# A change to a kernel

A Trainium2 kernel in raw Bass. Each change is traced through the code before it is run; then its result is given, and at the end why.

## The inputs

From the reference program:

~~~python
D_MODEL = 1024
BATCH = 1
SEQ = 4096
DEPTH = 1
DEC_BATCH = 8
DEC_SEQ = 1
PAST_LEN = 1024
PAGE_SIZE = 128
HEAD_DIM = 64
N_FOX_HEADS = 6
W_FOX = N_FOX_HEADS * HEAD_DIM
SSM_GROUP = 16
N_SSM_GROUPS = 24
W_SSM = N_SSM_GROUPS * SSM_GROUP
SSM_STATE = 64
N_MEM_HEADS = 4
W_MEM = N_MEM_HEADS * HEAD_DIM
N_MEM = 256
W_MIX = W_FOX + W_SSM + W_MEM
IN_SIZES = (W_FOX, W_FOX, W_FOX, N_FOX_HEADS, W_FOX, W_SSM, W_SSM, W_MEM, W_MEM)
D_IN = sum(IN_SIZES)
Q_BLOCK = 128
RMS_EPS = 1e-6
POOL_NUM = 5
POOL_DEN = 4
DT_MIN = 1e-3
DT_MAX = 1e-1
FORGET_BIAS_INIT = 2.0
kernel_name = 'hymba_fox_s5_memory_decoder_step'
~~~

The reference program's inputs, by name, type and shape:

~~~text
x_prompt: float32 [1, 4096, 1024]
x_sample: float32 [8, 1, 1024]
mem_prompt: float32 [1, 256, 1024]
cache_k: float32 [1, 80, 128, 6, 64]
cache_v: float32 [1, 80, 128, 6, 64]
cache_logf: float32 [1, 80, 128, 6]
state_ssm: float32 [1, 8, 24, 64, 2]
cache_mem_k: float32 [1, 8, 256, 4, 64]
cache_mem_v: float32 [1, 8, 256, 4, 64]
page_table: int32 [8, 8]
g_norm: float32 [1, 1024]
w_in: float32 [1, 1024, 2822]
b_f: float32 [1, 6]
lam_re: float32 [1, 24, 64]
lam_im: float32 [1, 24, 64]
log_dt: float32 [1, 24]
b_re: float32 [1, 24, 64, 16]
b_im: float32 [1, 24, 64, 16]
c_re: float32 [1, 24, 16, 64]
c_im: float32 [1, 24, 16, 64]
d_skip: float32 [1, 24, 16]
w_glu: float32 [1, 384, 384]
b_glu: float32 [1, 384]
g_mem: float32 [1, 1024]
w_mem_kv: float32 [1, 1024, 512]
w_out: float32 [1, 1024, 1024]
g_final: float32 [1024]
~~~

## The kernel

This version passes the check below. Parts that the changes do not touch are left out, as marked.

~~~python
from contextlib import ExitStack
import concourse.bass as bass
from concourse import mybir
F32 = mybir.dt.float32
F32R = mybir.dt.float32r
BF16 = mybir.dt.bfloat16
I32 = mybir.dt.int32
ALU = mybir.AluOpType
ACT = mybir.ActivationFunctionType
AX = mybir.AxisListType
P = 128
D = 1024
T = 4096
HD = 64
NF, WF = 6, 384
# ... lines 16 to 27 left out
def at(per, i, n):
    return per * (i + 1) + n
# ... lines 30 to 71 left out
class SsmConstants:
    NTG, NRG = 2, 4
# ... lines 74 to 258 left out
    def turn_tables(self, c, g0):
        M, A_, S_ = ALU.mult, ALU.add, ALU.subtract
        pool, tt, done, m_ = self.pool, self.tt, self.done, self.NTG
        gs = slice(g0, g0 + m_)
        uc, us = self.uc[:, gs], self.us[:, gs]
        pool.wait_ge(self.stored, 16 * self.n_stored)
        gp = self.part[:, 0:m_ * O_R].rearrange("p (g w) -> p g w", w=O_R)
        tmp = self.tmp[:, 0:m_ * NCH // 2].rearrange("p (g w) -> p g w", g=m_)
# ... lines 267 to 269 left out
        for j in range(self.ND):
            m = 1 << j
            sh = [P, m_, m]
# ... lines 273 to 281 left out
    def state_tables(self, c, g0):
        M, A_, S_ = ALU.mult, ALU.add, ALU.subtract
        pool, tt, done, m_ = self.pool, self.tt, self.done, self.NRG
        gs = slice(g0, g0 + m_)
# ... lines 286 to 290 left out
        sc = [P, m_, GC]
        b16 = self.tmp[:, 0:m_ * GC].rearrange("p (g c) -> p g c", c=GC)
# ... lines 293 to 318 left out
def project_prompt(nc, c, x_prompt, w_in, g_norm, k_out, v_out, ssm_c, a, o, past):
    TB = 512
# ... lines 321 to 705 left out
                        act.wait_ge(f_stored[slot], at(FPER, tb, 16 * (fm // FS)))
                        out, r0 = fstage[:, slot, :], m * P
                        if name == "u":
                            act.activation(out.rearrange("p (t n) -> p t n", n=NCB), bank[:].rearrange("p (n t) -> p t n", t=STEP),
                                           ACT.Copy).then_inc(evac_done, 1)
                            act.wait_ge(evac_done, at(NO, tb, n + 1))
                            act.dma_start(c.u_ft[r0:r0 + P, :, bass.ds(tb * NCB, NCB)], out.rearrange("p (t n) -> p t n", n=NCB)
                                          ).then_inc(f_stored[slot], 16)
                        else:
                            dram, row, scale = dest[name]
                            act.activation(out, bank[:], ACT.Silu if scale is None else ACT.Copy,
                                           scale=1.0 if scale is None else scale).then_inc(evac_done, 1)
                            act.wait_ge(evac_done, at(NO, tb, n + 1))
                            act.dma_start(dram[row + r0:row + r0 + P, bass.ds(tb * TB, TB)], out).then_inc(f_stored[slot], 16)
                        fm += 1
                    if n in turn_after and not last:
                        high(tb + 1, 1 - j, turn_after[n])
                    if last and m == (0 if si else 1):
                        act.wait_ge(sx_proj, si + 1)
                        if si:
                            act.wait_ge(sx_sum, 2 * si)
                        for r in range(SXQ):
                            act.activation(zq[:, r, 0:w], c.bank[si % 2][32 * r:32 * r + 8, 0:w], ACT.Copy).then_inc(sx_evac, 1)
                        act.wait_ge(sx_sum, 2 * (si + 1))
                        if name == "v":
                            act.activation(c.flogit[0:8, T // P, :], zst[:, si % 2, WF:WF + NF], ACT.Copy).then_inc(f_new, 1)
                        act.dma_start(c.zs[:, c0:c0 + w], zst[:, si % 2, 0:w]).then_inc(z_stored[si % 2], 16)
                        if name in z_out:
                            act.dma_start(z_out[name].rearrange("l b o h d -> (l b o) (h d)"), zst[:, si % 2, 0:WF]
                                          ).then_inc(z_stored[si % 2], 16)
                    if last and n + 1 == seg_end[NSEG - 3]:
                        act.wait_ge(f_dve, 3)
                        act.activation(fez, fza, ACT.Exp).then_inc(f_act, 1)
                        act.wait_ge(f_act, 1)
                        act.activation(fsp, fez, ACT.Ln, bias=1.0).then_inc(f_act, 1)
            blocks(act, body)
            for j in range(2):
                act.wait_ge(z_stored[j], z_at[NSEG - 2 + j])
            for sem_ in f_stored:
                act.wait_ge(sem_, at(FPER, NTB, 0))
            for sem_ in t_stored:
                act.wait_ge(sem_, at(TPER, NTB, 0))
def fox_prompt(nc, c, k_out, v_out):
    NB = T // 512
    NT = T // P
    KG = 4
    NG = NT // KG
    LASTB = NB - 1
    QS = 4
    SB, XB, NPRE, TB, OB, DB = 2, 2, 3, 5, 6, 7
    PS = 2 * KG
    HQ = 256
    k_h = k_out.rearrange("l o (t p) h d -> (l o h) p t d", p=P)
    v_h = v_out.rearrange("l o (g t p) h d -> (l o h) g p t d", p=P, t=KG)
    q_h = c.q_t.rearrange("(h d) t -> h d t", d=HD)
    g_h = c.gate_t.rearrange("(h d) t -> h d t", d=HD)
    m_h = c.mix_t.rearrange("(h d) t -> h d t", d=HD)
    c_h = c.negc_rows.rearrange("h (o t) -> h o t", o=1)
    pre = [(b, r, ch, 512 if ch < b else (r + 1) * P) for b in range(NB) for r in range(4) for ch in range(b + 1)]
    pre_end = [4 * (b + 1) * (b + 2) // 2 for b in range(NB)]
    NPR = len(pre)
    steps = [(b, r) for b in range(NB) for r in range(b + 1)]
    NST = len(steps)
    NMN = KG * NST
    begins = [steps.index((b, 0)) for b in range(NB)]
    ends = [steps.index((b, b)) for b in range(NB)]
    def q_from(s, i):
        b, r = steps[s]
        return i * P if r == b else 0
    COUNTS = {s: n for s, n in zip(range(1, 26), (5, 5, 6) + (5,) * 4 + (5, 5, 5, 5, 4) + (5, 5, 5, 5, 4, 4) + (5, 5, 5, 5, 4, 4, 4))}
    NEXT = {30: 4, 31: 4, 32: 4, 33: 5, 34: 5, 35: 2}
    first, at_ = {}, pre_end[2]
    for st_, n_ in COUNTS.items():
        first[st_] = (0, at_, at_ + n_)
        at_ += n_
    assert at_ == NPR
    at_ = 0
    for st_, n_ in NEXT.items():
        first[st_] = (1, at_, at_ + n_)
        at_ += n_
# ... lines 786 to 807 stand in the diff
    TURN = {29 + g: g for g in range(6)}
    FOLD = {(ends[b] + 3) % NST: b for b in range(NB)}
    FINISH = {(ends[b] + 4) % NST: b for b in range(NB)}
    COPY = {(ends[b] + 2) % NST: b for b in range(NB)}
    GS = 4
    groups = [list(range(begins[b] + r, min(begins[b] + r + GS, ends[b] + 1))) for b in range(NB) for r in range(0, b + 1, GS)]
    NGR = len(groups)
    group_of = {st: n for n, g_ in enumerate(groups) for st in g_}
    last_group = [group_of[ends[b]] for b in range(NB)]
    TOTAL = {(g_[-1] + 2) % NST: n for n, g_ in enumerate(groups)}
    NPS = 12
    with ExitStack() as s:
        def sb(name, shape, dt=F32):
            return s.enter_context(nc.sbuf_tensor(name, shape, dt))
        def sem(name):
            return nc.alloc_semaphore(name)
        q2 = sb("q2", [P, 2, 512])
        qhi = sb("qhi", [P, QS, 512], F32R)
        qlo = sb("qlo", [HD + 2, QS, 512], F32R)
        qone = sb("qone", [HD + 2, QS, 512], F32R)
        ktok = sb("ktok", [P, NT, HD])
        khl = sb("khl", [P, NT, 2, HD])
        kst = sb("kst", [P, T], F32R)
        kone = sb("kone", [HD + 2, T], F32R)
        v = sb("v_tok", [P, NT, HD])
        gate = sb("gate_a", [P, NB, HQ])
        ncol = sb("ncol", [P, NT])
        p = sb("p", [P, PS, 512])
        pm = sb("pm", [P, 2, 4, NB])
        nm = sb("nm", [P, 2, 4])
        mrow = sb("mrow", [4, QS, P], F32R)
        ps = sb("p_pairs", [P, NPS, 512])
        osb, dsb = sb("o_parts", [P, 2, 512]), sb("d_parts", [P, 512])
        zero, sel, halves = sb("zero_w", [P, HD]), sb("sel_w", [P, HD]), sb("halves_w", [P, HD])
        rec = sb("rec", [P, HQ])
        on = sb("on", [P, HQ])
        og = sb("og", [P, 2, HQ])
        q_in = [sem("q_in0"), sem("q_in1")]
        g_in = [sem(f"g_in{b}") for b in range(NB)]
        k_in, ones_set, w_set = sem("k_in"), sem("ones_set"), sem("w_set")
        c_in, ncol_set, k_part, q_part = sem("c_in"), sem("ncol_set"), sem("k_part"), sem("q_part")
        PIECES = (0, 1, 3, NG)
        qone_set, k_first_in = sem("qone_set"), [sem(f"k_first_in{i}") for i in range(3)]
        v_in = [sem(f"v_in{g}") for g in range(NG)]
        q_ready, khl_done, ktr, kst_done, kone_done = (sem(n) for n in ("q_ready", "khl_done", "ktr", "kst_done", "kone_done"))
        pre_s, pre_max, nm_done, nm_tr, mrow_done = (sem(n) for n in ("pre_s", "pre_max", "nm_done", "nm_tr", "mrow_done"))
        m_in = [sem(f"m_in{j}") for j in range(QS)]
        sc, ex, pv = sem("scores"), sem("exp_done"), sem("pv_done")
        paired, totaled = sem("paired"), sem("totaled")
        o_copied, d_copied, folded = sem("o_copied"), sem("d_copied"), sem("folded")
        s_turn = sem("store_turn")
        o_rec, o_norm, o_gated = sem("o_rec"), sem("o_norm"), sem("o_gated")
        o_stored = [sem("o_stored0"), sem("o_stored1")]
        block = s.enter_context(nc.Block())
        def heads(engine, body):
            for h in range(NF):
                body(h, h == 0, h == NF - 1)
        @block.sync
        def _(sp):
            def load_q(h, b):
                sp.dma_start(q2[0:HD, b % 2, :], q_h[h, :, 512 * b:512 * (b + 1)]).then_inc(q_in[b % 2], 16)
                sp.dma_start(q2[HD:P, b % 2, :], q_h[h, :, 512 * b:512 * (b + 1)]).then_inc(q_in[b % 2], 16)
                for r in range(2):
                    t0 = 512 * b + HQ * r
                    sp.dma_start(gate[HD * r:HD * (r + 1), b, :], g_h[h, :, t0:t0 + HQ]).then_inc(g_in[b], 16)
            def load_q_after(h, b, nh, nb):
                sp.wait_ge(q_ready, 3 * (NB * h + b + 1))
                load_q(nh, nb)
            def load_c(h):
                if not (isinstance(h, int) and h == 0):
                    sp.wait_ge(pre_s, NPR * h)
                sp.dma_start(kone[HD + 1:HD + 2, :].bitcast(F32), c_h[h]).then_inc(c_in, 16)
            def load_v(h, g):
                sp.dma_start(v[:, KG * g:KG * (g + 1), :], v_h[h, g]).then_inc(v_in[g], 16)
            def m_row(h, b):
                sp.wait_ge(mrow_done, NB * h + b + 1)
                sp.dma_start(qlo[HD:HD + 1, b % QS, :].bitcast(F32), mrow[:, b % QS, :].bitcast(F32)).then_inc(m_in[b % QS], 16)
            def store(h, b, n):
                sp.wait_ge(o_gated, NB * h + n + 1)
# ... lines 887 to 891 left out
            def body(h, is_first, last):
                for st in range(NST):
# ... lines 894 to 912 left out
                        if b == LASTB:
                            if not is_first:
                                store(h, b, -1)
                        else:
                            store(h, b, b)
                    if not last and st == begins[LASTB] - 1:
                        load_c(h + 1)
                    if not last and st > begins[LASTB] + 1:
                        g = st - 1 - begins[LASTB]
                        sp.wait_ge(pv, at(NMN, h, KG * st - KG))
                        load_v(h + 1, g - 1)
                if not last:
                    sp.wait_ge(pv, at(NMN, h + 1, -KG))
                    load_v(h + 1, NG - 2)
                    m_row(h + 1, ROWS_END[NST - 1])
            def load_k_piece(i):
                t0, t1 = KG * PIECES[i], KG * PIECES[i + 1]
                sp.dma_start(ktok[:, t0:t1, :], k_h[0, :, t0:t1]).then_inc(k_first_in[i], 16)
            load_k_piece(0)
            load_q(0, 0)
            load_k_piece(1)
            load_c(0)
            load_q(0, 1)
            load_k_piece(2)
            for g in range(NG):
                load_v(0, g)
            load_q_after(0, 0, 0, 2)
            m_row(0, 0)
            load_q_after(0, 1, 0, 3)
            m_row(0, 1)
            m_row(0, 2)
            load_q_after(0, 2, 0, 4)
            load_q_after(0, 3, 0, 5)
            heads(sp, body)
            store(NF, LASTB, -1)
            for j in range(2):
                sp.wait_ge(o_stored[j], at(32 * NB // 2, NF, 0))
        @block.gpsimd
        def _(pool):
            pool.memset(kone[HD:HD + 1, :].bitcast(F32), 1.0).then_inc(ones_set, 1)
            pool.wait_ge(ones_set, 1)
            pool.tensor_copy(ncol[:], c.negc[:, 0, :]).then_inc(ncol_set, 1)
            pool.wait_ge(ncol_set, 1)
            pool.memset(zero[:], 0.0).then_inc(w_set, 1)
            pool.memset(sel[:], 0.0).then_inc(w_set, 1)
            pool.wait_ge(w_set, 2)
            for g in range(4):
                pool.memset(sel[32 * g:32 * g + 1, :], 1.0).then_inc(w_set, 1)
                pool.wait_ge(w_set, 3 + g)
            for r in range(2):
                pool.tensor_copy(halves[HD * r:HD * (r + 1), :], c.ident[HD * r:HD * (r + 1), HD * r:HD * (r + 1)]).then_inc(w_set, 1)
                pool.wait_ge(w_set, 7 + r)
        @block.vector
        def _(dve):
            dve.sem_inc(pre_max, 2 * NPR)
            dve.sem_inc(o_norm, NB)
            dve.sem_inc(paired, 2 * NST)
            for j in range(2):
                dve.sem_inc(o_stored[j], 32 * NB // 2)
            def split_k(h):
                dve.wait_ge(k_in, 16 * h)
                dve.tensor_copy(khl[:, :, 0, :].bitcast(F32R), ktok[:]).then_inc(khl_done, 1)
                dve.wait_ge(khl_done, 2 * h + 1)
                dve.tensor_tensor(khl[:, :, 1, :].bitcast(F32R), ktok[:], khl[:, :, 0, :], ALU.subtract).then_inc(khl_done, 1)
            def split_q(h, b):
                n, d = 3 * (NB * h + b), b % QS
                dve.wait_ge(q_in[b % 2], 32 * (NB // 2 * h + b // 2 + 1))
                dve.tensor_copy(qhi[:, d, :], q2[:, b % 2, :]).then_inc(q_ready, 1)
                dve.wait_ge(q_ready, n + 1)
                dve.tensor_copy(qone[0:HD, d, :], qhi[0:HD, d, :].bitcast(F32)).then_inc(q_ready, 1)
                dve.tensor_tensor(qlo[0:HD, d, :], q2[0:HD, b % 2, :], qhi[0:HD, d, :].bitcast(F32), ALU.subtract).then_inc(q_ready, 1)
            def k_one(h, g):
                dve.wait_ge(kst_done, NG * h + g + 1)
                dve.tensor_copy(ncol[:, KG * g:KG * (g + 1)], c.negc[:, h, KG * g:KG * (g + 1)]).then_inc(kone_done, 1)
                dve.tensor_copy(kone[0:HD, 512 * g:512 * (g + 1)], kst[0:HD, 512 * g:512 * (g + 1)].bitcast(F32)
                                ).then_inc(kone_done, 1)
            def maxima(h, n0, n1):
                for n in range(n0, n1):
                    b, r, ch, w = pre[n]
# ... lines 992 to 998 stand in the diff
                        dve.tensor_reduce(nm[:, b % 2, :], pm[:, b % 2, :, 0:b + 1], AX.X, ALU.max, negate=True
                                          ).then_inc(nm_done, 1)
            def row(h, b):
                dve.wait_ge(nm_tr, NB * h + b + 1)
                dve.tensor_copy(mrow[:, b % QS, :], c.bank[TB][0:4, 0:P]).then_inc(mrow_done, 1)
            def normalize(h, b):
                dve.wait_ge(folded, NB * h + b + 1)
                dve.reciprocal(rec[:], c.bank[TB][:, HQ:2 * HQ]).then_inc(o_rec, 1)
                dve.wait_ge(o_rec, NB * h + b + 1)
                dve.tensor_tensor(on[:], c.bank[TB][:, 0:HQ], rec[:], ALU.mult).then_inc(o_norm, 1)
            def gated(h, b, bb):
                dve.wait_ge(o_norm, at(NB, h, b + 1))
                dve.wait_ge(g_in[bb], 32 * (h + (1 if b >= 0 else 0)))
                dve.wait_ge(o_stored[bb % 2], at(32 * NB // 2, h, 32 * (b // 2)))
                dve.tensor_tensor(og[:, bb % 2, :], on[:], gate[:, bb, :], ALU.mult).then_inc(o_gated, 1)
            def pairs(h, st):
                used = group_of[st - NPS // 2] if st >= NPS // 2 else group_of[st - NPS // 2 + NST] - NGR
                for i in range(2):
                    n = KG * st + 2 * i
                    q0, q1 = q_from(st, 2 * i), q_from(st, 2 * i + 1)
                    out = ps[:, (2 * st + i) % NPS, :]
                    dve.wait_ge(ex, at(NMN, h, n + 2))
                    dve.wait_ge(totaled, at(4 * NGR, h, 4 * (used + 1)))
                    if q1 > q0:
                        dve.tensor_copy(out[:, q0:q1], p[:, n % PS, q0:q1])
                    dve.tensor_tensor(out[:, q1:512], p[:, n % PS, q1:512], p[:, (n + 1) % PS, q1:512], ALU.add).then_inc(paired, 1)
            def body(h, is_first, last):
                for st in range(NST):
                    if st == 0 and not is_first:
                        dve.wait_ge(sc, NMN * h)
                        split_q(h, 3)
                    b = FINISH.get(st)
                    if b == LASTB:
                        b = None if is_first else -1
                    if b is not None:
                        normalize(h, b)
                    ahead, n0, n1 = first.get(st, (0, 0, 0))
                    if last and ahead:
                        n1 = n0
                    head_ = h + ahead
                    maxima(head_, n0, min(n0 + 1, n1))
                    if b is not None:
                        gated(h, b, b % NB)
                    maxima(head_, n0 + 1, n1)
                    if st or not is_first:
                        pairs(h, st - 1)
                    if st in ROWS_MID:
                        row(h, ROWS_MID[st])
                    if st in SPLIT and not (last and SPLIT[st][0]):
                        up, qb = SPLIT[st]
                        dve.wait_ge(sc, NMN * h + KG * (ends[(qb - QS) % NB] + 1))
                        split_q(h + up, qb)
                    if not last:
                        if st == 27:
                            split_k(h + 1)
                        if st in TURN:
                            k_one(h + 1, TURN[st])
                        if st == NST - 1:
                            k_one(h + 1, NG - 2)
                            k_one(h + 1, NG - 1)
                        if st in ROWS_END:
                            row(h + 1, ROWS_END[st])
            def split_k_piece(i):
                t0, t1 = KG * PIECES[i], KG * PIECES[i + 1]
                dve.wait_ge(k_first_in[i], 16)
                dve.tensor_copy(khl[:, t0:t1, 0, :].bitcast(F32R), ktok[:, t0:t1]).then_inc(k_part, 1)
                dve.wait_ge(k_part, 2 * i + 1)
                ins = dve.tensor_tensor(khl[:, t0:t1, 1, :].bitcast(F32R), ktok[:, t0:t1], khl[:, t0:t1, 0, :], ALU.subtract)
                ins.then_inc(k_part, 1)
                if i + 2 == len(PIECES):
                    dve.wait_ge(k_part, 2 * i + 2)
                    dve.sem_inc(khl_done, 2)
            def low_q(b):
                dve.wait_ge(q_part, 2 * (b + 1))
                dve.tensor_tensor(qlo[0:HD, b, :], q2[0:HD, b % 2, :], qhi[0:HD, b, :].bitcast(F32), ALU.subtract).then_inc(q_ready, 3)
            dve.memset(qone[HD:HD + 2, :, :].bitcast(F32), 1.0).then_inc(qone_set, 1)
            dve.wait_ge(qone_set, 1)
            dve.memset(qone[HD:HD + 1, :, :].bitcast(F32), 0.0).then_inc(qone_set, 1)
            split_k_piece(0)
            low_q(0)
            split_k_piece(1)
            maxima(0, 0, pre_end[0])
            low_q(1)
            maxima(0, pre_end[0], pre_end[0] + 4)
            row(0, 0)
            split_k_piece(2)
            maxima(0, pre_end[0] + 4, pre_end[1])
            low_q(2)
            maxima(0, pre_end[1], pre_end[1] + 4)
            row(0, 1)
            maxima(0, pre_end[1] + 4, pre_end[2])
# ... lines 1090 to 1096 left out
        def _(act):
# ... lines 1098 to 1103 left out
            def copy_sums(h, b, st):
                act.wait_ge(pv, at(NMN, h, KG * (st - 1)))
# ... lines 1106 to 1108 left out
            def copy_totals(h, b):
                act.wait_ge(totaled, at(4 * NGR, h, 4 * (last_group[b] + 1) if b >= 0 else 0))
                if not (isinstance(h, int) and h == 0 and b == 0):
                    act.wait_ge(folded, NB * h + b)
                act.activation(dsb[:], c.bank[DB][:], ACT.Copy).then_inc(d_copied, 1)
            def body(h, is_first, last):
                for st, (b, r) in enumerate(steps):
                    for i in range(KG):
                        n = KG * st + i
                        if i == 0 and r == 0:
                            act.wait_ge(kone_done, 2 * (NG * h + b + 1))
                        if i == 0:
                            act.wait_ge(pv, at(NMN, h, KG * (st - 1)))
                            act.wait_ge(paired, at(2 * NST, h, 2 * (st - 1)))
                        act.wait_ge(sc, NMN * h + n + 1)
                        q0 = q_from(st, i)
                        act.activation(p[:, n % PS, q0:512], c.bank[score_bank[n]][:, q0:512], ACT.Exp,
                                       bias=ncol[:, KG * r + i:KG * r + i + 1]).then_inc(ex, 1)
                        if i == 1 and st in COPY:
                            if COPY[st] < LASTB:
                                copy_sums(h, COPY[st], st)
                            elif not is_first:
                                copy_sums(h, -1, st)
                        if i == 1 and st in FOLD:
                            if FOLD[st] < LASTB:
                                copy_totals(h, FOLD[st])
                            elif not is_first:
                                copy_totals(h, -1)
                        if i == 1 and st == NST - 1 and not last:
                            k_turned(h + 1, NG - 2)
                    if not last and st in TURN:
                        k_turned(h + 1, TURN[st])
                if not last:
                    k_turned(h + 1, NG - 1)
            def high_q(b):
                act.wait_ge(q_in[b % 2], 32 * (b // 2 + 1))
                act.activation(qhi[:, b, :], q2[:, b % 2, :], ACT.Copy).then_inc(q_part, 1)
                act.wait_ge(q_part, 2 * b + 1)
                if b == 0:
                    act.wait_ge(qone_set, 2)
                act.activation(qone[0:HD, b, :], qhi[0:HD, b, :].bitcast(F32), ACT.Copy).then_inc(q_part, 1)
            def k_first(g):
                src = c.bank[OB + g % 2]
                act.wait_ge(ktr, g + 1)
                act.activation(kst[:, 512 * g:512 * (g + 1)], src[:], ACT.Copy).then_inc(kst_done, 1)
                act.activation(kone[0:HD, 512 * g:512 * (g + 1)], src[0:HD, :], ACT.Copy).then_inc(kone_done, 2)
            high_q(0)
            k_first(0)
            high_q(1)
            k_first(1)
            k_first(2)
            high_q(2)
            k_first(3)
            high_q(3)
            for g in range(4, NG):
                k_first(g)
            act.wait_ge(ncol_set, 1)
            heads(act, body)
            copy_sums(NF, -1, 1)
            copy_totals(NF, -1)
        @block.tensor
        def _(pe):
            pe.sem_inc(pv, NMN)
            pe.sem_inc(totaled, 4 * NGR)
            def bank_t_free(h, use):
                kind, n = use
                if kind == "rows":
                    pe.wait_ge(mrow_done, NB * h + n + 1)
                elif kind == "keys":
                    pe.wait_ge(kst_done, NG * h + n + 1)
                else:
                    pe.wait_ge(o_norm, at(NB, h, n + 1))
            def turn_k(h, g):
                pe.wait_ge(khl_done, 2 * (h + 1))
                for t in range(KG):
                    tr = pe.transpose(c.bank[TB][:, t * P:(t + 1) * P],
                                      khl[:, KG * g + t, :, :].rearrange("p a d -> p (a d)"), c.ident[:])
                tr.then_inc(ktr, 1)
            def maxima_to_rows(h, b):
# ... lines 1188 to 1208 stand in the diff
                        mm = pe.matmul(bank[:, w - P:w], c.identb[:], c.mask_qk[:], start=False, stop=True,
                                       skip_group_check=True)
                    mm.then_inc(pre_s, 1)
            def sums(h, st):
                b, r = steps[st]
                n0 = KG * st
                if r == 0:
                    pe.wait_ge(o_copied, at(NB, h, b))
                if r == b:
                    pe.wait_ge(v_in[b], 16 * (h + (1 if st >= 0 else 0)))
                for i in range(KG):
                    pe.wait_ge(ex, at(NMN, h, n0 + i + 1))
                    q0 = q_from(st, i)
                    half = i % 2
                    rows = slice(HD * half, HD * (half + 1))
                    pe.matmul(c.bank[OB][rows, q0:512], v[:, KG * r + i, :], p[:, (n0 + i) % PS, q0:512],
                              start=(r == 0 and q0 == 0), stop=(r == b and i >= 2), skip_group_check=True).then_inc(pv, 1)
                    if b == 0 and i == 0:
                        pe.matmul(c.bank[OB][HD:P, :], zero[:], p[:, n0 % PS, :], start=True, stop=False, skip_group_check=True)
            def totals(h, gr):
                of_ = groups[gr]
                b, r = steps[of_[0]]
                shift = 0 if gr >= 0 else NST
                if r == 0:
                    pe.wait_ge(d_copied, at(NB, h, b if gr >= 0 else b - NB))
                pe.wait_ge(paired, at(2 * NST, h, 2 * (of_[-1] - shift + 1)))
                tiles = [(st - shift, i) for st in of_ for i in range(2)]
                if b < 2:
                    for k in range(1, 4):
                        pe.matmul(c.bank[DB][32 * k:32 * (k + 1), :], zero[:, 0:32], ps[:, 2 * tiles[0][0] % NPS, :], start=True, stop=False,
                                  skip_group_check=True, tile_position=(0, 32 * k))
                for k, (st, i) in enumerate(tiles):
                    q0, row = q_from(st, 2 * i), 32 * (k % 4)
                    mm = pe.matmul(c.bank[DB][row:row + 32, q0:512], c.ones[:, 0:32], ps[:, (2 * st + i) % NPS, q0:512],
                                   start=(r == 0 and k < 4 and (k == 0 or b >= 2)), stop=True, skip_group_check=True,
                                   tile_position=(0, row))
                mm.then_inc(totaled, 4)
            def fold(h, b):
                pe.wait_ge(o_copied, at(NB, h, b + 1))
                pe.wait_ge(d_copied, at(NB, h, b + 1))
                for w, x, t0 in ((halves, osb[:, b % 2], 0), (sel, dsb, HQ)):
                    for r in range(2):
                        mm = pe.matmul(c.bank[TB][HD * r:HD * (r + 1), t0:t0 + HQ], w[:], x[:, HQ * r:HQ * (r + 1)],
                                       start=True, stop=True, skip_group_check=True)
                mm.then_inc(folded, 1)
            def body(h, is_first, last):
                use = (h, ("rows", 2))
                for st, (b, r) in enumerate(steps):
                    if r == 0:
                        pe.wait_ge(m_in[b % QS], 16 * (NB // QS * h + b // QS + 1))
                    ahead, n0, n1 = first.get(st, (0, 0, 0))
                    if last and ahead:
                        n1 = n0
                    cut = cuts(n0, n1)
                    for i in range(KG):
                        n, j = KG * st + i, KG * r + i
                        q0 = q_from(st, i)
                        bank = c.bank[score_bank[n]]
                        bank_free(h, "score", n)
                        pe.matmul(bank[:, q0:512], kst[:, j * P:(j + 1) * P], qhi[:, b % QS, q0:512], start=True, stop=False)
                        mm = pe.matmul(bank[:, q0:512], kone[0:HD + 1, j * P:(j + 1) * P], qlo[0:HD + 1, b % QS, q0:512],
                                       start=False, stop=True)
                        if r == b:
                            mm = pe.matmul(bank[:, q0:q0 + P], c.identb[:], c.mask_kq[:], start=False, stop=True,
                                           skip_group_check=True)
                        mm.then_inc(sc, 1)
                        first_pass(h + ahead, cut[i], cut[i + 1])
                        if i == 0 and st == NST - 1 and not last:
                            bank_t_free(*use)
                            turn_k(h + 1, NG - 2)
                            use = (h + 1, ("keys", NG - 2))
                    if st in ROWS_MID:
                        bank_t_free(*use)
                        maxima_to_rows(h, ROWS_MID[st])
                        use = (h, ("rows", ROWS_MID[st]))
                    if not last and (st in TURN or st == NST - 1):
                        g = TURN.get(st, NG - 1)
                        bank_t_free(*use)
                        turn_k(h + 1, g)
                        use = (h + 1, ("keys", g))
                    if st or not is_first:
                        sums(h, st - 1)
                    if st in TOTAL and (groups[TOTAL[st]][-1] < st or not is_first):
                        totals(h, TOTAL[st] - (0 if groups[TOTAL[st]][-1] < st else NGR))
                    if st in FOLD and (FOLD[st] < LASTB or not is_first):
                        fb = FOLD[st] if FOLD[st] < LASTB else -1
                        bank_t_free(*use)
                        fold(h, fb)
                        use = (h, ("fold", fb))
                    if not last and st in ROWS_END:
                        bank_t_free(*use)
                        maxima_to_rows(h + 1, ROWS_END[st])
                        use = (h + 1, ("rows", ROWS_END[st]))
            def turn_first(g):
                pe.wait_ge(k_part, 2 * min(i for i in range(1, len(PIECES)) if g < PIECES[i]))
                if g >= 2:
                    pe.wait_ge(kone_done, 2 * (g - 1))
                for t in range(KG):
                    tr = pe.transpose(c.bank[OB + g % 2][:, t * P:(t + 1) * P],
                                      khl[:, KG * g + t, :, :].rearrange("p a d -> p (a d)"), c.ident[:])
                tr.then_inc(ktr, 1)
# ... lines 1310 to 1327 stand in the diff
            pe.wait_ge(w_set, 8)
            pe.wait_ge(kone_done, 2 * NG)
            heads(pe, body)
            sums(NF, -1)
            totals(NF, -1)
            pe.wait_ge(o_norm, at(NB, NF, -1))
            fold(NF, -1)
def memory_prompt(nc, c, mem, g_mem, w_kv, mk_out, mv_out):
    NB = T // 512
    MT = NMEM // P
    NHP = NM // 2
    with ExitStack() as s:
        def sb(name, shape, dt=F32):
            return s.enter_context(nc.sbuf_tensor(name, shape, dt))
        def sem(name):
            return s.enter_context(nc.semaphore(name))
        x = sb("mem_x", [P, MT, D])
        w = sb("mem_w", [P, KD, 2 * WM])
        gm = sb("mem_g", [P, KD])
        xt = sb("mem_xt", [P, KD, NMEM])
        junk = sb("mem_junk", [P, D], BF16)
        ss, rin, rstd = sb("mem_ss", [P, MT]), sb("mem_rin", [P, MT]), sb("mem_rstd", [P, MT])
        kv = sb("mem_kv", [P, MT, 2 * WM])
        kt = sb("mem_kt", [P, 2, NMEM])
        q = sb("mem_q", [P, 2, 2, 512])
        gate = sb("mem_gate", [P, 2, NHP, 512])
        nmax, tot, rtot = sb("mem_nmax", [P, 2, NM]), sb("mem_tot", [P, 2, NM]), sb("mem_rtot", [P, 2, NM])
        p = sb("mem_p", [P, 2, NM, NMEM])
        pn = sb("mem_pn", [P, 2, NM, NMEM])
        pt = sb("mem_pt", [P, 2, NM, MT, 512])
        og = sb("mem_og", [P, 2, NHP, 512])
        loaded, step, powed, pe1 = sem("mem_loaded"), sem("mem_step"), sem("mem_powed"), sem("mem_pe")
        q_in = [sem("mem_q_in0"), sem("mem_q_in1")]
        s_done, max_done, exp_done, norm_done, tr_done, pt_done = (
            sem(n) for n in ("mem_s", "mem_max", "mem_exp", "mem_norm", "mem_tr", "mem_ptd"))
        r_done, o_done, og_done = sem("mem_r"), sem("mem_o"), sem("mem_ogd")
        o_stored = [sem("mem_st0"), sem("mem_st1")]
        kv_stored, turn = sem("mem_kv_stored"), sem("mem_turn")
        block = s.enter_context(nc.Block())
        NT = 4
        q_v = c.qm_t.rearrange("(a p) (b t) -> b p a t", p=P, t=512)
        g_v = c.gate_t[WF + WS:D].rearrange("(a p) (b t) -> b p a t", p=P, t=512)
        m_v = c.mix_t[WF + WS:D].rearrange("(a p) (b t) -> b p a t", p=P, t=512)
        @block.sync
        def _(sp):
            with nc.allow_non_contiguous_dma(reason="1024 gains"):
                sp.dma_start(gm[:], g_mem.rearrange("o (k p) -> p (o k)", p=P)).then_inc(loaded, 16)
            sp.dma_start(x[:], mem.rearrange("o (t p) d -> p (o t) d", p=P)).then_inc(loaded, 16)
            sp.dma_start(w[:], w_kv.rearrange("o (k p) n -> p (o k) n", p=P)).then_inc(loaded, 16)
            def load(i, j):
                sp.dma_start(q[:, j], q_v[2 * i + j]).then_inc(q_in[j], 16)
                sp.dma_start(gate[:, j], g_v[2 * i + j]).then_inc(q_in[j], 16)
            def store(i, j):
                sp.wait_ge(og_done, at(2 * NHP, i, NHP * (j + 1)))
                sp.sem_inc(turn, 1)
                sp.dma_start(m_v[2 * i + j], og[:, j]).then_inc(o_stored[j], 16)
            load(0, 0)
            load(0, 1)
            with sp.Fori(0, NB // 2 - 1) as i:
                for j in range(2):
                    store(i, j)
                    load(i + 1, j)
            for j in range(2):
                store(NB // 2 - 1, j)
        @block.gpsimd
        def _(pool):
            pool.wait_ge(step, MT + 1)
            pool.tensor_tensor(rstd[:], rin[:], c.minus_half[:, 0:MT], ALU.pow).then_inc(powed, 1)
        @block.vector
        def _(dve):
            dve.sem_inc(og_done, 2 * NHP)
            dve.sem_inc(pt_done, 4 * NT)
            dve.sem_inc(norm_done, 2 * NT * NM)
            dve.wait_ge(loaded, 48)
            for t in range(MT):
                dve.tensor_tensor_reduce(junk[:], x[:, t, :], x[:, t, :], 1.0, 0.0, ALU.mult, ALU.add,
                                         ss[:, t:t + 1]).then_inc(step, 1)
                dve.wait_ge(step, t + 1)
            dve.tensor_scalar(rin[:], ss[:], 1.0 / D, EPS, ALU.mult, ALU.add).then_inc(step, 1)
# ... lines 1407 to 1418 left out
            def prepare(i, j, t):
                n = 4 * j + t
                for a in range(2):
                    dve.wait_ge(s_done, 16 * i + 2 * n + a + 1)
                    dve.tensor_reduce(nmax[:, t % 2, a:NM:2],
                                      c.bank[2 * (t % 2) + a][:].rearrange("p (h k) -> p h k", h=2), AX.X, ALU.max,
# ... lines 1425 to 1541 left out
class Past:
    CP = 4
# ... lines 1544 to 1569 left out
    def load_keys(self, nc, sp, a, c, i, buf):
        ck = a["cache_k"].rearrange("o n p h d -> (o n) p (h d)")
        k, q = self.keys(buf, i)
        b, n0 = i // self.chunks, self.CP * (i % self.chunks)
        sp.dma_start(q, c.zs[b, CQ:CQ + WF].partition_broadcast(P)).then_inc(self.k_in[i % 2], 16)
        for n in range(self.CP):
            at_ = b * self.npg + n0 + n
            page = sp.value_load(self.pages[0:1, at_:at_ + 1], min_val=0, max_val=a["cache_v"].shape[1] - 1)
            sp.dma_start(k[:, n, :], ck[page]).then_inc(self.k_in[i % 2], 16)
    def scores(self, dve, i, buf):
        k, q = self.keys(buf, i)
        b, n0 = i // self.chunks, self.CP * (i % self.chunks)
# ... lines 1582 to 1584 left out
        dve.tensor_reduce(self.qk[:, b, n0:n0 + self.CP], k.rearrange("p n (h d) -> p n h d", d=HD), AX.X, ALU.add
# ... lines 1586 to 1818 left out
def sample_attend(nc, c, a, past):
# ... lines 1820 to 1824 left out
    with ExitStack() as s:
# ... lines 1826 to 1885 left out
        def _(dve):
# ... lines 1887 to 1895 left out
            done(dve.tensor_reduce(new[:, 0, :], qk[:].rearrange("b (h d) -> b h d", d=HD), AX.X, A_))
# ... lines 1897 to 1913 left out
            done(dve.tensor_reduce(mx[:, 0:BH].rearrange("p (b h) -> p b h", h=NF), sc[:].rearrange("p b n h -> p b h n"), AX.X, ALU.max))
            dve.wait_ge(m_in, 32)
            for t in range(NMT):
                done(dve.tensor_tensor(prod[:], mk[:, :, t, :], mq[:], M))
                done(dve.tensor_reduce(ms[:, :, t, :], prod[:].rearrange("p b (h d) -> p b h d", d=HD), AX.X, A_))
            done(dve.tensor_reduce(mx[:, BH:].rearrange("p (b h) -> p b h", h=NM), ms[:].rearrange("p b t h -> p b h t"), AX.X, ALU.max))
# ... lines 1920 to 1929 left out
            done(dve.tensor_reduce(part[:, 0:BH].rearrange("p (b h) -> p b h", h=NF), sc[:].rearrange("p b n h -> p b h n"), AX.X, A_))
            done(dve.tensor_reduce(part[:, BH:].rearrange("p (b h) -> p b h", h=NM), ms[:].rearrange("p b t h -> p b h t"), AX.X, A_))
# ... lines 1932 to 1995 left out
def mix_out(nc, c, a, y_prompt, y_sample):
    NB, TB = T // 256, 256
# ... lines 1998 to 2270 left out
        c.bank = [s.enter_context(nc.psum_tensor(f"bank{i}", [P, 512], F32)) for i in range(8)]
# ... lines 2272 to 2295 left out
def kernel(**inputs):
# ... lines 2297 to 2301 left out
    for name in INS:
        x = np.ascontiguousarray(inputs[name])
        arrays[f"in_{name}"] = x
        a[name] = nc.dram_tensor(f"in_{name}", x.shape, mybir.dt.from_np(x.dtype), kind="ExternalInput").ap()
    for name, shape in OUTS:
        o[name] = nc.dram_tensor(f"out_{name}", shape, F32, kind="ExternalOutput").ap()
# ... lines 2308 to 2310 left out
~~~

## The check

Each version is built for the chip and then run in the instruction-level simulator with its race detector on. The run must end, and the outputs must be finite and agree with the reference within bounds. A version can fail by a data race, a semaphore race, a deadlock, NaN or inf, wrong values, a read of memory that it has not written, or a refusal by the build. The simulator fills memory that was never written with NaN and refuses most reads of bytes that still belong to an earlier tile. The race detector takes semaphore waits and drains, with what follows from them, as order. Queue order serves between TensorE's matmuls and transposes, except in the row-tile case below; on another engine it does not order a compute instruction's write after an earlier compute instruction's read, whatever the distance. It also counts as data races, when nothing orders them, two engines on one PSUM bank and 32-partition quadrant, reads included; two matmuls from different row tiles of one tiling mode into one bank and quadrant; and two Pool instructions in which different Q7 cores both read or both write the same 16 partitions, the cores being counted from each operand's start partition. A wait on an engine's compute instruction covers its earlier compute instructions. Most reads of SBUF or PSUM bytes last written under another tensor's name are refused, padding included.

## Change 1, to the kernel above

~~~diff
--- before.py
+++ after.py
@@ -786,22 +786,30 @@
     assert at_ == pre_end[2]
     def cuts(n0, n1):
         return [n0 + (n1 - n0) * i // KG for i in range(KG + 1)]
-    score_bank = [XB - SB + i if st_ not in first else XB - SB + (KG * st_ + i) % SB for st_ in range(NST) for i in range(KG)]
+    NXB = SB + NPRE
+    score_bank, first_bank = {}, {}
     uses = []
     for st_ in range(NST):
         ahead_, n0_, n1_ = first.get(st_, (0, 0, 0))
         cut_ = cuts(n0_, n1_)
         for i in range(KG):
-            uses.append(("score", 0, KG * st_ + i, score_bank[KG * st_ + i]))
-            uses += [("first", ahead_, m_, XB + m_ % NPRE) for m_ in range(cut_[i], cut_[i + 1])]
-    held = {}
-    latest = {}
-    for turn_ in (-1, 0):
-        for kind_, ahead_, m_, bank_ in uses:
-            if turn_ == 0:
-                k_, at_head, m2 = latest[bank_]
-                held[kind_, m_] = (k_, at_head - ahead_, m2)
-            latest[bank_] = (kind_, turn_ + ahead_, m_)
+            score_bank[KG * st_ + i] = len(uses) % NXB
+            uses.append(("score", 0, KG * st_ + i, len(uses) % NXB))
+            for m_ in range(cut_[i], cut_[i + 1]):
+                first_bank[m_] = len(uses) % NXB
+                uses.append(("first", ahead_, m_, len(uses) % NXB))
+    def holders(is_last):
+        held_, latest = {}, {}
+        for turn_ in (-1, 0):
+            for kind_, ahead_, m_, bank_ in uses:
+                if turn_ == 0:
+                    if is_last and ahead_:
+                        continue
+                    k_, at_head, m2 = latest[bank_]
+                    held_[kind_, m_] = (k_, at_head - ahead_, m2)
+                latest[bank_] = (kind_, turn_ + ahead_, m_)
+        return held_
+    held, held_last = holders(False), holders(True)
     ROWS_MID = {4: 3, 8: 4, 13: 5, 19: 6, 26: 7}
     ROWS_END = {31: 0, 33: 1, 35: 2}
     SPLIT = {2: (0, 4), 6: (0, 5), 9: (0, 6), 14: (0, 7), 18: (1, 0), 24: (1, 1), 29: (1, 2)}
@@ -992,7 +1000,7 @@
                     dve.wait_ge(pre_s, NPR * h + n + 1)
                     if r == 0 and ch == 0 and not (isinstance(h, int) and NB * h + b < 2):
                         dve.wait_ge(nm_done, NB * h + b - 1)
-                    dve.tensor_reduce(pm[:, b % 2, r, ch:ch + 1], c.bank[XB + n % NPRE][:, 0:w], AX.X, ALU.max
+                    dve.tensor_reduce(pm[:, b % 2, r, ch:ch + 1], c.bank[first_bank[n]][:, 0:w], AX.X, ALU.max
                                       ).then_inc(pre_max, 1)
                     if n + 1 == pre_end[b]:
                         dve.wait_ge(pre_max, at(NPR, h + 1, n + 1))
@@ -1188,21 +1196,24 @@
                 pe.wait_ge(nm_done, NB * h + b + 1)
                 pe.transpose(c.bank[TB][0:4, 0:P], nm[:, b % 2, :], c.ident[:]).then_inc(nm_tr, 1)
             def bank_free(h, kind, n):
-                was, dh, m = held[kind, n]
+                was, dh, m = (held_last if h == NF - 1 and kind == "score" else held)[kind, n]
                 if was == "score":
                     pe.wait_ge(ex, at(NMN, h + dh, m + 1))
                 else:
                     pe.wait_ge(pre_max, at(NPR, h + dh + 1, m + 1))
-            def first_pass(h, n0, n1):
+            def first_pass(h, n0, n1, alone=False):
                 for n in range(n0, n1):
                     b, r, ch, w = pre[n]
                     if r == 0 and ch == 0:
                         pe.wait_ge(q_ready, 3 * (NB * h + b + 1))
                         pe.wait_ge(kone_done, 2 * (NG * h + b + 1))
                         pe.wait_ge(c_in, 16 * (h + 1))
-                    bank_free(h, "first", n)
+                    if alone:
+                        pe.wait_ge(pre_max, at(NPR, 1, max([m + 1 for m in range(n) if first_bank[m] == first_bank[n]], default=0)))
+                    else:
+                        bank_free(h, "first", n)
                     q = slice(r * P, (r + 1) * P)
-                    bank = c.bank[XB + n % NPRE]
+                    bank = c.bank[first_bank[n]]
                     mm = pe.matmul(bank[:, 0:w], qone[:, b % QS, q], kone[:, 512 * ch:512 * ch + w],
                                    start=True, stop=True)
                     if ch == b:
@@ -1310,18 +1321,18 @@
             turn_first(0)
             pe.wait_ge(ones_set, 1)
             pe.wait_ge(qone_set, 2)
-            first_pass(0, 0, pre_end[0])
+            first_pass(0, 0, pre_end[0], True)
             turn_first(1)
             turn_first(2)
-            first_pass(0, pre_end[0], pre_end[0] + 4)
+            first_pass(0, pre_end[0], pre_end[0] + 4, True)
             maxima_to_rows(0, 0)
-            first_pass(0, pre_end[0] + 4, pre_end[1])
+            first_pass(0, pre_end[0] + 4, pre_end[1], True)
             turn_first(3)
-            first_pass(0, pre_end[1], pre_end[1] + 4)
+            first_pass(0, pre_end[1], pre_end[1] + 4, True)
             pe.wait_ge(mrow_done, 1)
             maxima_to_rows(0, 1)
             for g in range(4, NG):
-                first_pass(0, pre_end[1] + 2 * g - 4, pre_end[1] + 2 * g - 2)
+                first_pass(0, pre_end[1] + 2 * g - 4, pre_end[1] + 2 * g - 2, True)
                 turn_first(g)
             pe.wait_ge(mrow_done, 2)
             maxima_to_rows(0, 2)
~~~

### Trace

1. The hunks in order.
   - Hunk 1 replaces fixed score banks 0/1 (0 to 3 in steps without a first pass) and first-pass banks 2 to 4. Both kinds now rotate over banks 0 to 4 (`NXB = SB + NPRE` = 5). It adds `first_bank`, `holders` and `held_last`, and builds `held` through `holders(False)`.
   - Hunk 2 has `maxima` read `c.bank[first_bank[n]]`.
   - Hunk 3 changes `bank_free` (semaphores `ex`, `pre_max`), adds `alone` to `first_pass`, and moves its output bank.
   - Hunk 4 passes `True` for all five opening `first_pass` calls.

2. Sizes. NB = 8, so NST = 36, NMN = 144 and NPR = 4·36 = 144. `COUNTS` covers m = 24..143 and `NEXT` covers m = 0..23 (4+4+4+5+5+2 = 24 = `pre_end[2]`). Every m therefore has a `first_bank` and every n a `score_bank`. `uses` has 288 entries. The banks reach 4; TB = 5, OB = 6 and DB = 7 stay apart, and `turn_first` uses 6 and 7.

3. Does the PE issue order match `uses`? In `body`, each i runs `bank_free(h, "score", n)`, the score matmuls, then `first_pass(h + ahead, cut[i], cut[i + 1])`. The list is built as score i, then m in `cut_[i]..cut_[i+1]`. They match. ACT reads `score_bank[n]` and DVE reads `first_bank[n]`, the same tables PE writes through.

4. First trips. Step 0 takes indices 0..3 (banks 0..3) and the first score of step 1 takes index 4 (bank 4). Step 1 has 5 firsts with cuts [0,1,2,3,5], giving the pattern S F S F S F S F F. Its first F is index 5, bank 0, held by score 0, so PE waits for `ex` at `at(144, h, 1)`. `at(per, i, n)` is per·(i+1)+n, the numbering the other users of `ex` have (`at(NMN, h, n + 2)` in `pairs`). The seed of `ex` is in lines left out.

5. Wrap between heads. Step 35 has indices 282..287, S S F S S F. The last holders are bank 3: score 141; bank 4: first 22; bank 0: score 142; bank 1: score 143; bank 2: first 23. For head h the ahead firsts are stored with head -1+1 = 0, so dh = 0 for a score. PE then waits for `pre_max` ≥ 144·(h+2)+m+1. The seed is `2 * NPR` = 288 and reduction m of head h brings 288+144h+m+1, which is equal. For an ahead first held by a score of the current turn, dh = 0-1 = -1 and h is the next head, so `ex` is taken for the current head. Correct.

6. Last head. `body` sets `n1 = n0` for the ahead steps, so those firsts never run. Would scores in steps 30 to 35 wait for reductions that never come? `holders(True)` skips them in turn 0 without updating `latest`, and `bank_free` takes `held_last` for scores when `h == NF - 1`. Firsts of the last head with ahead 0 end at step 25, before anything is skipped, so `held` fits them. Firsts of head NF-1 issued during head NF-2 also correctly use `held`. No hang arises.

7. Preamble banks. Step 30 starts at index 120+120 = 240, and following the pattern gives m 0..23 these banks: 1,3,0,2, 4,1,3,0, 2,4,1,3, 0,2,4,1,2, 4,1,3,0,1, 4,2. The `alone` wait takes the largest earlier m in the same bank: m5 waits for 0, m9 for 4, m15 for 10, m16 for 13, m17 for 14, m18 for 15, m19 for 11, m20 for 12, m21 for 18, m22 for 17, m23 for 16. The wait value `at(NPR, 1, m+1)` = 288+m+1 is the count that head-0 reduction m brings. With no earlier user it is 288, the seed.

8. Can the preamble hang? The shortest distance above is 3, the distance the old three banks forced. DVE order is 0..3, 4..7, `row(0,0)`, 8..11, 12..15, `row(0,1)`, 16..23. PE issues 4..7 and rows 0, then 8..11, 12..15, rows 1, then 16..23 between key turns. Before m16, PE needs reduction 13, which DVE does before `row(0, 1)`. No cycle.

9. Suspicion: head 0 has no turn before it. Scores of step 0 on banks 0, 1 and 3 have as holders scores 142, 143 and 141 of head -1, at values of at most 144. A seeded `ex` meets these at once, yet the preamble wrote m20 to bank 0, m21 to bank 1 and m19 to bank 3. In later heads the intervening score would have waited for that reduction; in head 0 no such score ran. Could the score overwrite an unread first pass, or meet DVE in the bank? Before `heads(pe, body)`, PE runs `maxima_to_rows(0, 2)`, with `pe.wait_ge(nm_done, NB * h + b + 1)` = 3. DVE raises `nm_done` for b = 2 only after `dve.wait_ge(pre_max, at(NPR, h + 1, n + 1))` with n+1 = 24. All 24 reductions are thus complete before the first score, and PE's wait orders it.

10. Deadlock in the steady state. In a 5-first step, the score at position 6 waits for the F at position 1 (n0). DVE reduces n0 after its step st-1 and after `normalize`, whose `folded` comes from PE's fold at step st-1, already issued. F at 7 waits for `ex` of score i=1. Besides `sc`, and `kone_done` where r = 0, ACT's i=0 waits are `pv` for sums up to st-2 and `paired` up to st-2, both produced in step st-1. F at 8 waits for n0+1, behind `gated`; formerly n0+4 likewise waited for n0+1 at distance 3, so this adds no dependency. In a 6-first step (cuts [0,1,3,4,6]) the scores wait only for scores or the previous step. DVE's `SPLIT` waits name scores at or before their step (step 29 needs ends[6] = 27).

11. Head ends. At st 0 DVE waits for `sc` 144h before `split_q(h, 3)`. PE reaches those scores with waits only on step-34/35 reductions, which DVE does in the `maxima` of those steps. `k_one` at 29 to 34 waits for ACT's `k_turned` after exps already scored. No cycle is visible; SP lines 894 to 912 are left out, and their waits are unchanged.

12. Bank conflicts and accumulation. A PE write follows the completion wait of its bank's only preceding reader; DVE waits for `pre_s` and ACT for `sc`. The Trainium skill's PSUM page has `first_mm` clear the whole bank's bits on the written quadrants; each new group opens with `start=True` over all columns later read, and the mask matmuls follow its `stop=True` with `start=False` and `skip_group_check=True`, on columns it has written. No two groups are open in one bank.

13. Operands and names. Banks 0 and 1 have the same shape as 2 to 4. Dicts replace the list with the same keys. `max` has a default. Build rules are untouched.

14. The riskiest access is head 0's opening scores on banks 0, 1 and 3, closed by `maxima_to_rows(0, 2)` and its `nm_done` wait. No fault remains on the printed lines; a pass is expected.

Verdict before the run: it passes the check (chance of passing: 90 in 100).

### Result

The version passed the check. It also gave the right result on a Trainium2 chip.

## Why change 1 passed

A near version deadlocked:

~~~text
DeadlockException: Deadlock detected!
simulate(): machine quiescent with 28 timeline(s) still parked — deadlock:
  The program has branches, so an instruction said to be still to come may never run.
  Core 0: PE is stuck at I-23699 (Matmult, kernel.py:1275): pre_max (Sem180) is 1152 and must be >= 1153. Everything found on this core that adds to it has run; DVE I-13051 (TensorRedu
~~~

From that version to this one:

~~~diff
--- before.py
+++ after.py
@@ -799,12 +799,16 @@
                 first_bank[m_] = len(uses) % NXB
                 uses.append(("first", ahead_, m_, len(uses) % NXB))
-    held = {}
-    latest = {}
-    for turn_ in (-1, 0):
-        for kind_, ahead_, m_, bank_ in uses:
-            if turn_ == 0:
-                k_, at_head, m2 = latest[bank_]
-                held[kind_, m_] = (k_, at_head - ahead_, m2)
-            latest[bank_] = (kind_, turn_ + ahead_, m_)
+    def holders(is_last):
+        held_, latest = {}, {}
+        for turn_ in (-1, 0):
+            for kind_, ahead_, m_, bank_ in uses:
+                if turn_ == 0:
+                    if is_last and ahead_:
+                        continue
+                    k_, at_head, m2 = latest[bank_]
+                    held_[kind_, m_] = (k_, at_head - ahead_, m2)
+                latest[bank_] = (kind_, turn_ + ahead_, m_)
+        return held_
+    held, held_last = holders(False), holders(True)
     ROWS_MID = {4: 3, 8: 4, 13: 5, 19: 6, 26: 7}
     ROWS_END = {31: 0, 33: 1, 35: 2}
@@ -1193,5 +1197,5 @@
                 pe.transpose(c.bank[TB][0:4, 0:P], nm[:, b % 2, :], c.ident[:]).then_inc(nm_tr, 1)
             def bank_free(h, kind, n):
-                was, dh, m = held[kind, n]
+                was, dh, m = (held_last if h == NF - 1 and kind == "score" else held)[kind, n]
                 if was == "score":
                     pe.wait_ge(ex, at(NMN, h + dh, m + 1))
~~~

The easiest break is the last head. Both kinds of matmul now rotate over five shared banks, so a score's previous holder may be a first pass issued ahead for the next head. The last head issues none of those: `body` on the PE sets `n1 = n0`, and so does the DVE's.

The near version still named them as holders. In step 30 the uses run S F S F S F S F at indices 240 to 247. First m = 0 takes index 241, bank 1, and score 123 takes index 246, bank 1 again. Its stored entry has `dh` = 1, so with h = 5 the wait is `at(NPR, 7, 1)` = 144·8+1 = 1153. The seed 2·144 plus six heads of 144 gives 1152, the value in the message. The message prints both values and a PE matmul; that it is score 123 is likely, derived from the code.

`if is_last and ahead_: continue` drops the unissued uses, and `held_last if h == NF - 1 and kind == "score"` selects that table. Score 123 then waits for `ex` of score 116 (index 236, bank 1), which runs.

The rule comes from the code: a wait may name only a use that is issued, or one whose count a seed already covers, as with the scores of head -1 in step 9. The kernel before the change, as printed, gave those steps score banks 0 and 1, apart from first-pass banks 2 to 4.

The trace in hindsight. The forecast was right, and step 6 decided it: it asked whether scores in steps 30 to 35 wait for reductions that never come, and closed that with `holders(True)` and `held_last`. Its statement holds; the near run shows the unmet count it feared, 1153 against 1152.

Step 11 is false in "waits only on step-34/35 reductions". Score 140 (index 282, bank 2) follows score 138 (index 277), so it waits for `ex`. After it, `bank_t_free(*use)` also waits for `kst_done` before `turn_k(h + 1, NG - 2)`. Neither makes a cycle, and the run ended.

The opening banks in step 7 and the `nm_done` wait in step 9 recount correctly. The pass settles the cycle doubts of steps 8, 10 and 11 for the simulator. Step 4's seed of `ex` rested on left-out lines.

To carry over. When two kinds of work begin to share rotating PSUM banks and a reuse wait names the previous holder from a table, check the first and last loop trips, where some listed uses are never issued. Compute the semaphore value that the wait asks for there against the total ever reached.
